# Normalising and splitting the attention output during the attention phase, through a DRAM staging tile, with matching buffer and slot changes

A Trainium2 kernel in Tile, reviewed for correctness before it was run.

## The reference

~~~python
import math
import jax, jax.numpy as jnp
from jax import lax
import numpy as np
D_MODEL = 1024
BATCH = 1
SEQ = 1024
DEPTH = 1
HEAD_DIM = 64
MIX_WIDTH = D_MODEL
A_HEADS = (MIX_WIDTH // 2) // HEAD_DIM
A_KV_HEADS = 2
A_GROUP = A_HEADS // A_KV_HEADS
B_HEADS = (MIX_WIDTH // 2) // HEAD_DIM
WINDOW = 128
BLOCK = 128
D_FF = 4 * D_MODEL
EPS = 1e-6
A_Q_W = A_HEADS * HEAD_DIM
A_KV_W = A_KV_HEADS * HEAD_DIM
B_W = B_HEADS * HEAD_DIM
IN_SPLITS = tuple(np.cumsum([A_Q_W, A_KV_W, A_KV_W, B_W, B_W, B_W]).tolist())
IN_WIDTH = A_Q_W + 2 * A_KV_W + 3 * B_W + B_HEADS
kernel_name = "hybrid_swa_sinks_fox_sqrelu"
def rmsnorm(x, g):
    x32 = x.astype(jnp.float32)
    y = x32 * lax.rsqrt(jnp.mean(x32 * x32, axis=-1, keepdims=True) + EPS)
    return (y * g.astype(jnp.float32)).astype(x.dtype)
def alibi_slopes(n):
    return jnp.exp2(-(8.0 / n) * (jnp.arange(n, dtype=jnp.float32) + 1.0))
def swa_sinks_attention(q, k, v, sinks):
    b, s, _, d = q.shape
    nb = s // BLOCK
    scale = 1.0 / math.sqrt(d)
    qb = q.reshape(b, nb, BLOCK, A_KV_HEADS, A_GROUP, d)
    pad = ((0, 0), (BLOCK, 0), (0, 0), (0, 0))
    kp = jnp.pad(k, pad).reshape(b, nb + 1, BLOCK, A_KV_HEADS, d)
    vp = jnp.pad(v, pad).reshape(b, nb + 1, BLOCK, A_KV_HEADS, d)
    kb = jnp.concatenate([kp[:, :-1], kp[:, 1:]], axis=2)
    vb = jnp.concatenate([vp[:, :-1], vp[:, 1:]], axis=2)
    scores = jnp.einsum('bnqkgd,bnskd->bnkgqs', qb, kb).astype(jnp.float32) * scale
    qpos = BLOCK + jnp.arange(BLOCK)
    kpos = jnp.arange(2 * BLOCK)
    dist = qpos[:, None] - kpos[None, :]
    band = (dist >= 0) & (dist < WINDOW)
    first_pad = (jnp.arange(nb) == 0)[:, None, None] & (kpos < BLOCK)[None, None, :]
    valid = band[None] & ~first_pad
    slopes = alibi_slopes(A_HEADS).reshape(A_KV_HEADS, A_GROUP)
    alibi = -slopes[:, :, None, None] * dist.astype(jnp.float32)[None, None]
    scores = scores + alibi[None, None]
    scores = jnp.where(valid[None, :, None, None], scores, -jnp.inf)
    sink = sinks.astype(jnp.float32).reshape(1, 1, A_KV_HEADS, A_GROUP, 1, 1)
    m = jnp.maximum(jnp.max(scores, axis=-1, keepdims=True), sink)
    p = jnp.exp(scores - m)
    denom = jnp.sum(p, axis=-1, keepdims=True) + jnp.exp(sink - m)
    p = (p / denom).astype(v.dtype)
    out = jnp.einsum('bnkgqs,bnskd->bnqkgd', p, vb)
    return out.reshape(b, s, A_HEADS, d)
def forgetting_attention(q, k, v, log_f):
    b, s, h, d = q.shape
    nb = s // BLOCK
    scale = 1.0 / math.sqrt(d)
    c = jnp.cumsum(log_f, axis=1)
    c_keys = jnp.transpose(c, (0, 2, 1))
    qb = jnp.moveaxis(q.reshape(b, nb, BLOCK, h, d), 1, 0)
    cb = jnp.moveaxis(c.reshape(b, nb, BLOCK, h), 1, 0)
    kpos = jnp.arange(s)
    def block_step(args):
        qi, ci, i = args
        sc = jnp.einsum('bqhd,bshd->bhqs', qi, k).astype(jnp.float32) * scale
        bias = jnp.transpose(ci, (0, 2, 1))[..., None] - c_keys[:, :, None, :]
        qpos = i * BLOCK + jnp.arange(BLOCK)
        causal = kpos[None, :] <= qpos[:, None]
        sc = jnp.where(causal[None, None], sc + bias, -jnp.inf)
        p = jax.nn.softmax(sc, axis=-1).astype(v.dtype)
        return jnp.einsum('bhqs,bshd->bqhd', p, v)
    out = lax.map(block_step, (qb, cb, jnp.arange(nb)))
    return jnp.moveaxis(out, 0, 1).reshape(b, s, h, d)
def setup_inputs(seed: int = 0) -> dict:
    key = jax.random.key(seed)
    ks = jax.random.split(key, 14)
    f32 = jnp.float32
    x = jax.random.normal(ks[0], (BATCH, SEQ, D_MODEL), f32)
    attn_norm_g = 1.0 + 0.02 * jax.random.normal(ks[1], (D_MODEL,), f32)
    w_in = jax.random.normal(ks[2], (D_MODEL, IN_WIDTH), f32) * D_MODEL ** -0.5
    b_forget = 2.0 + 0.5 * jax.random.normal(ks[3], (B_HEADS,), f32)
    q_norm_a = 1.0 + 0.02 * jax.random.normal(ks[4], (HEAD_DIM,), f32)
    k_norm_a = 1.0 + 0.02 * jax.random.normal(ks[5], (HEAD_DIM,), f32)
    sink_logits = 0.5 * jax.random.normal(ks[6], (A_HEADS,), f32)
    q_norm_b = 1.0 + 0.02 * jax.random.normal(ks[7], (HEAD_DIM,), f32)
    k_norm_b = 1.0 + 0.02 * jax.random.normal(ks[8], (HEAD_DIM,), f32)
    w_out = jax.random.normal(ks[9], (MIX_WIDTH, D_MODEL), f32) * MIX_WIDTH ** -0.5
    mlp_norm_g = 1.0 + 0.02 * jax.random.normal(ks[10], (D_MODEL,), f32)
    w_up = jax.random.normal(ks[11], (D_MODEL, D_FF), f32) * D_MODEL ** -0.5
    w_down = jax.random.normal(ks[12], (D_FF, D_MODEL), f32) * D_FF ** -0.5
    return {"x": x, "attn_norm_g": attn_norm_g, "w_in": w_in, "b_forget": b_forget,
            "q_norm_a": q_norm_a, "k_norm_a": k_norm_a, "sink_logits": sink_logits,
            "q_norm_b": q_norm_b, "k_norm_b": k_norm_b, "w_out": w_out,
            "mlp_norm_g": mlp_norm_g, "w_up": w_up, "w_down": w_down}
def reference(x, attn_norm_g, w_in, b_forget, q_norm_a, k_norm_a, sink_logits,
              q_norm_b, k_norm_b, w_out, mlp_norm_g, w_up, w_down):
    b, s, _ = x.shape
    for _layer in range(DEPTH):
        xn = rmsnorm(x, attn_norm_g)
        proj = jnp.einsum('bsd,de->bse', xn, w_in)
        qa, ka, va, qb, kb, vb, f_logit = jnp.split(proj, IN_SPLITS, axis=-1)
        qa = rmsnorm(qa.reshape(b, s, A_HEADS, HEAD_DIM), q_norm_a)
        ka = rmsnorm(ka.reshape(b, s, A_KV_HEADS, HEAD_DIM), k_norm_a)
        va = va.reshape(b, s, A_KV_HEADS, HEAD_DIM)
        out_a = swa_sinks_attention(qa, ka, va, sink_logits)
        qb = rmsnorm(qb.reshape(b, s, B_HEADS, HEAD_DIM), q_norm_b)
        kb = rmsnorm(kb.reshape(b, s, B_HEADS, HEAD_DIM), k_norm_b)
        vb = vb.reshape(b, s, B_HEADS, HEAD_DIM)
        log_f = jax.nn.log_sigmoid(f_logit.astype(jnp.float32) + b_forget.astype(jnp.float32))
        out_b = forgetting_attention(qb, kb, vb, log_f)
        mixed = jnp.concatenate([out_a.reshape(b, s, A_Q_W), out_b.reshape(b, s, B_W)], axis=-1)
        x = x + jnp.einsum('bse,ed->bsd', mixed, w_out)
        hn = rmsnorm(x, mlp_norm_g)
        hid = jnp.square(jax.nn.relu(jnp.einsum('bsd,df->bsf', hn, w_up)))
        x = x + jnp.einsum('bsf,fd->bsd', hid, w_down)
    return x
_drawn_inputs = setup_inputs
def setup_inputs(seed=0):
    import zlib
    import numpy as np
    out = dict(_drawn_inputs(seed))
    spreads = {}
    factors = {'attn_norm_g': 4.898,
     'q_norm_a': 8.0,
     'k_norm_a': 8.0,
     'q_norm_b': 8.0,
     'k_norm_b': 8.0,
     'mlp_norm_g': 8.97,
     'sink_logits': 8.0}
    for name, (base, spread) in spreads.items():
        noise = np.random.default_rng([zlib.crc32(name.encode()), seed]).standard_normal(out[name].shape)
        drawn = base * np.exp(spread * noise) if base else spread * noise
        out[name] = __import__('jax').numpy.asarray(drawn.astype(out[name].dtype))
    for name, factor in factors.items():
        out[name] = (out[name] * factor).astype(out[name].dtype)
    return out
~~~

## The kernel before

This version passed the check below.

Parts that the change does not touch are left out, as marked.

~~~python
import math
from contextlib import ExitStack, nullcontext
import concourse.bass as bass
import concourse.tile as tile
from concourse import mybir
from concourse._compat import with_exitstack
F32 = mybir.dt.float32
F32R = mybir.dt.float32r
BF16 = mybir.dt.bfloat16
AF = mybir.ActivationFunctionType
ALU = mybir.AluOpType
AX = mybir.AxisListType
PSUM = bass.MemoryType.PSUM
P = 128
D = 1024
S = 1024
KT = D // P
NT = S // P
HD = 64
NH = 8
FF = 4096
NF = FF // P
NJ = NF // 2
EPS = 1e-6
WN = 392
NW = 7
NWARM = 8
HPO = 8000
HPA = 5000
NU = 4
NS = 4
DEPTH = 2
ORDER_B = (0, 2, 1, 3)
ORDER_END = (1, 3, 0, 2)
PACE = (
    0, 0, 0, 0, 0, 0, 8, 10,
    9, 10, 11, 12, 13, 14, 15, 16,
    19, 20, 21, 22, 23, 24, 25, 26,
    27, 28, 29, 30, 31, 32, 33, 34,
    36, 38, 39, 41, 42, 43, 45, 46,
)
BIG = 1e30
@with_exitstack
def hybrid_layer(
    ctx: ExitStack,
    tc: tile.TileContext,
    xT: bass.AP,
    x: bass.AP,
    vecs: bass.AP,
    w_a0: bass.AP,
    w_a1: bass.AP,
    w_b: bass.AP,
    w_o: bass.AP,
    w_u: bass.AP,
    w_d: bass.AP,
    yT: bass.AP,
):
    nc = tc.nc
    def mm(out, lhsT, rhs, start, stop):
        return nc.tensor.matmul(out, lhsT, rhs, start=start, stop=stop)
    def split(hi, lo, src, hi_eng, lo_eng):
        if hi_eng is nc.scalar:
            hi_eng.copy(hi, src)
# ... lines 64 to 66 left out
    def rsqrt(pool, out, t, shape, tag):
        r0 = pool.tile(shape, F32, tag=tag + "r0", name="r0")
        u = pool.tile(shape, F32, tag=tag + "u", name="u")
        nc.scalar.activation(r0, t, AF.Ln)
        nc.scalar.activation(r0, r0, AF.Exp, scale=-0.5)
        nc.vector.tensor_tensor(out=u, in0=r0, in1=r0, op=ALU.mult)
        nc.vector.tensor_tensor(out=u, in0=u, in1=t, op=ALU.mult)
        nc.vector.tensor_scalar(
            out=u, in0=u, scalar1=-0.5, scalar2=1.5, op0=ALU.mult, op1=ALU.add
        )
        nc.vector.tensor_tensor(out=out, in0=r0, in1=u, op=ALU.mult)
    cp = ctx.enter_context(tc.tile_pool(name="cp", bufs=1))
    ident = cp.tile([P, P], F32, name="ident")
    nc.gpsimd.memset(ident, 0.0)
    nc.gpsimd.affine_select(
        out=ident, in_=ident, pattern=[[-1, P]], compare_op=ALU.not_equal,
        fill=1.0, base=0, channel_multiplier=1,
    )
    ident_b = cp.tile([P, P], BF16, name="ident_b")
    nc.vector.tensor_copy(ident_b, ident)
    ones1 = cp.tile([P, 1], F32, name="ones1")
    nc.vector.memset(ones1, 1.0)
    vt = cp.tile([P, 36], F32, name="vt")
# ... lines 90 to 92 left out
        vt[:, a:b] for a, b in ((0, 8), (8, 16), (16, 20), (20, 28), (28, 36))
    )
    nsnk = cp.tile([P, NH], F32, name="nsnk")
    nc.vector.tensor_scalar_mul(nsnk, snk, -1.0)
    gqk = cp.tile([P, 2], F32, name="gqk")
    for i in range(2):
        nc.vector.tensor_tensor(
            out=gqk[:, i : i + 1], in0=vec[:, 2 * i : 2 * i + 1],
            in1=vec[:, 2 * i + 1 : 2 * i + 2], op=ALU.mult,
        )
    nc.vector.tensor_scalar_mul(gqk, gqk, -0.25 / math.sqrt(HD))
    rstd = cp.tile([P, NT], F32, name="rstd")
    ep2 = cp.tile([P, NT], F32, name="ep2")
    rqk = cp.tile([P, NT, 6], F32, name="rqk")
    mix_d = tc.dram_tile([KT, P, S], F32, name="mix_d")
    part_d = tc.dram_tile([KT, P, S], F32, name="part_d")
    h_d = tc.dram_tile([KT, P, S], F32, name="h_d")
    hid_d = tc.dram_tile([7, NJ, P, 512], F32, name="hid_d")
    c_d = tc.dram_tile([NH, S], F32, name="c_d")
    rd_d = tc.dram_tile([2 * NH, S], F32, name="rd_d")
    nm_a, dn_a = (cp.tile([P, NH, NT], F32, name=name) for name in ("nm_a", "dn_a"))
    dn_b = [cp.tile([P, 2, NT], F32, name=f"dn_b{i}") for i in range(2)]
    st_in = ExitStack()
    xg_p = st_in.enter_context(tc.tile_pool(name="xg_p", bufs=1, side="left"))
    xh = xg_p.tile([P, KT, S], F32R, name="xh")
    xl = xg_p.tile([P, KT, S], F32R, name="xl")
    wp = st_in.enter_context(tc.tile_pool(name="wp", bufs=1, side="left"))
    at = ExitStack()
    ap1 = at.enter_context(tc.tile_pool(name="ap1", bufs=1, side="right"))
    ap2 = at.enter_context(tc.tile_pool(name="ap2", bufs=1, side="right"))
    maskd = ap2.tile([P, P], F32, tag="mt", name="maskd", bufs=2)
    nc.gpsimd.memset(maskd, 0.0)
    nc.gpsimd.affine_select(
        out=maskd, in_=maskd, pattern=[[-1, P]], compare_op=ALU.is_ge,
        fill=BIG, base=0, channel_multiplier=1,
    )
    mask_b = cp.tile([P, P], BF16, name="mask_b")
    nc.vector.tensor_copy(mask_b, maskd)
    qk_t = lambda name: ap1.tile([P, NT, 384], F32, tag="qk", name=name, bufs=2)
    def w_tiles():
        return [
            wp.tile([P, WN], dt, tag=tag, name=tag, bufs=n)
# ... lines 135 to 137 left out
    ps0 = st0.enter_context(tc.tile_pool(name="ps0", bufs=1, space=PSUM))
    qps = [ps0.tile([P, 512], F32, name=f"qps{t}") for t in range(NT)]
    warm = ap2.tile([P, 512], BF16, tag="u", name="warm", bufs=NU)
    nc.vector.memset(warm, 0.0)
    for _ in range(NWARM):
        mm(qps[7], warm[:, :P], warm, True, True)
    halves = [slice(c * 512, (c + 1) * 512) for c in range(2)]
    for k in range(KT):
        xr = ap2.tile([P, S], F32, tag="s", name="xr", bufs=NS)
        wr, wh, wl = w_tiles()
        nc.sync.dma_start(xr[:, halves[0]], xT[k * P : (k + 1) * P, halves[0]])
        nc.sync.dma_start(wr[:, :384], w_a0[:, k, :])
        nc.sync.dma_start(xr[:, halves[1]], xT[k * P : (k + 1) * P, halves[1]])
        split(wh[:, :384], wl[:, :384], wr[:, :384], nc.vector, nc.gpsimd if k else nc.vector)
        for cs in halves:
            nc.scalar.activation(xh[:, k, cs], xr[:, cs], AF.Copy, scale=ga[:, k : k + 1])
            nc.vector.scalar_tensor_tensor(
                out=xl[:, k, cs], in0=xr[:, cs], scalar=ga[:, k : k + 1],
                in1=xh[:, k, cs].bitcast(F32), op0=ALU.mult, op1=ALU.subtract,
            )
        passes = ((xh, wh), (xh, wl), (xl, wh))
# ... lines 159 to 162 left out
        for t, j in order:
            x_, w_ = passes[j]
            mm(
                qps[t][:, :384], x_[:, k, t * P : (t + 1) * P], w_[:, :384],
                k == 0 and j == 0, k == KT - 1 and j == 2,
            )
    q0 = qk_t("q0")
# ... lines 170 to 174 left out
    pa = psa.enter_context(tc.tile_pool(name="pa", bufs=1, space=PSUM, reuse_waits="tile"))
    psd = ExitStack()
    pd = psd.enter_context(tc.tile_pool(name="pd", bufs=2, space=PSUM, reuse_waits="tile"))
    def load_w(src, n):
        his, los = [], []
        for k in range(KT):
            wr, wh, wl = w_tiles()
            nc.sync.dma_start(wr[:, :n], src[:, k, :])
            with tc.high_priority(offset=HPO):
                split(wh[:, :n], wl[:, :n], wr[:, :n], nc.scalar, nc.gpsimd)
            his.append(wh)
            los.append(wl)
        return his, los
    def proj(w, n, t):
        his, los = w
        ps = pd.tile([P, 512], F32, tag="pd", name="ps")
        tsl = slice(t * P, (t + 1) * P)
        for k in range(KT):
            mm(ps[:, :n], xh[:, k, tsl], his[k][:, :n], k == 0, False)
            mm(ps[:, :n], xh[:, k, tsl], los[k][:, :n], False, False)
            mm(ps[:, :n], xl[:, k, tsl], his[k][:, :n], False, k == KT - 1)
        return ps
    def qknorm(x, nh, tlo, thi, r=None):
        n = thi - tlo
        w = nh * HD
        sq = ap2.tile([P, 1024], F32, tag="sq", name="sq", bufs=1)
        sqv = sq[:, : n * w].rearrange("p (t c) -> p t c", t=n)
        xv = x[:, tlo:thi, :w]
        nc.gpsimd.tensor_tensor(out=sqv, in0=xv, in1=xv, op=ALU.mult)
        ss, r0, u = (
            ap2.tile([P, 16], F32, tag=tag, name=tag, bufs=2)[:, : n * nh]
# ... lines 206 to 222 left out
        if r is None:
            rv = ap2.tile([P, 16], F32, tag="r", name="r", bufs=2)[:, : n * nh]
# ... lines 225 to 236 left out
    def split_v(src, name):
        v = ap1.tile([P, NT, P], F32R, tag="v", name=name, bufs=2)
# ... lines 239 to 248 left out
    def turn(x, col, w, c, name):
        pt = pa.tile([P, 512], F32, tag="tr", name=name, bufs=2)
# ... lines 251 to 257 left out
    def tiles_q_a(g, c):
        for j in range(2):
            qa[g, j, c] = ap2.tile([P, 2, 512], F32R, tag="q1", name=f"q1a{g}{j}", bufs=4)
# ... lines 261 to 267 left out
    def make_q_b(x, p):
        q1 = [ap2.tile([P, S], F32R, tag="q1", name=f"q1b{p}{h}", bufs=4) for h in range(2)]
# ... lines 270 to 276 left out
    k2_of = [ap2.tile([P, S], F32R, name=f"k2z{i}") for i in range(2)]
# ... lines 278 to 285 left out
    def make_k_a(x, col):
        k1 = [ap2.tile([P, S], F32R, tag="k1", name=f"k1a{g}", bufs=2) for g in range(2)]
# ... lines 288 to 293 left out
    def make_k_b(x, col, p, h):
        k1 = ap2.tile([P, S], F32R, tag="k1", name=f"k1b{p}{h}", bufs=2)
# ... lines 296 to 302 left out
    def evict_pt(pt, cols):
        hi = ap2.tile([P, 512], F32R, tag="pth", name="pth", bufs=2)
        lo = ap2.tile([P, 512], F32R, tag="ptl", name="ptl", bufs=2)
# ... lines 306 to 311 left out
    rt = cp.tile([P, NT], F32, name="rt")
    for t in range(NT):
        xq = ap2.tile([P, S], F32, tag="s", name="xq", bufs=NS)
# ... lines 315 to 323 left out
    z = ap2.tile([P, NT, NH], F32, name="z")
# ... lines 325 to 333 left out
    def forget_gates():
        zf = z.rearrange("p t h -> p (t h)")
        zt = ap2.tile([P, 4, NT * NH], F32, tag="sq", name="zt", bufs=1)
# ... lines 337 to 354 left out
        lft = ap2.tile([NH, S], F32, tag="s", name="lft", bufs=NS)
        cT = ap2.tile([NH, S], F32, tag="s", name="cT", bufs=NS)
        for c in range(2):
            pt = pa.tile([P, 512], F32, tag="tr", name="ptf", bufs=2)
# ... lines 359 to 361 left out
        onef = ap2.tile([NH, NT, P], F32, tag="bias", name="onef", bufs=2)
# ... lines 363 to 369 left out
        off = ap2.tile([NH, NT], F32, name="off")
# ... lines 371 to 392 left out
    ab = [ap2.tile([P, 4, 256], F32, tag="bias", name=f"ab{g}", bufs=2) for g in range(2)]
    dist = ap2.tile([P, 256], F32, tag="mt", name="dist", bufs=2)
    nc.gpsimd.iota(
        dist, pattern=[[-1, 256]], base=P, channel_multiplier=1,
        allow_small_or_imprecise_dtypes=True,
    )
    nc.gpsimd.affine_select(
        out=dist, in_=dist, pattern=[[-1, 256]], compare_op=ALU.is_ge, fill=BIG,
        base=P, channel_multiplier=1,
    )
    nc.gpsimd.affine_select(
        out=dist, in_=dist, pattern=[[1, 256]], compare_op=ALU.is_ge, fill=BIG,
        base=-1, channel_multiplier=-1,
# ... lines 406 to 408 left out
    def scores_a(g, i):
        lo = 0 if i else P
        kr = slice(max(i - 1, 0) * P, max(i - 1, 0) * P + 256)
        pts = [
            ap2.tile([P, 2, 256], F32, tag=("u", "s")[j], name=f"sa{j}", bufs=(NU, NS)[j])
# ... lines 414 to 416 left out
        for h in range(2):
            sp = pa.tile([P, 2, 256], F32, tag="sc", name="sp", bufs=2)
            for j in range(2):
                qs = qa[g, j, i // 4][:, h, (i % 4) * P : (i % 4 + 1) * P]
                mm(sp[:, j, :], qs, k1a[g][:, kr], True, False)
                pe = mm(sp[:, j, :], qs, k2_of[g][:, kr], False, True)
            for j in range(2):
                hh = 2 * j + h
# ... lines 425 to 438 left out
    def mix_a(pts, g, i):
        pv = pa.tile([P, 512], F32, tag="pv", name="pv", bufs=2)
        kbs = ([i - 1] if i else []) + [i]
        for n, kb in enumerate(kbs):
            tp = pa.tile([P, 512], F32, tag="tr", name="tpa", bufs=2)
            c0 = (kb - i + 1) * P
            for hh in range(4):
                nc.tensor.transpose(
                    tp[:, hh * P : (hh + 1) * P], pts[hh // 2][:, hh % 2, c0 : c0 + P], ident
                )
            hi, lo_ = evict_pt(tp, slice(0, 512))
            mm(pv, va[g][:, kb, :], hi, n == 0, False)
            mm(pv, va[g][:, kb, :], lo_, False, n == len(kbs) - 1)
        tmp = ap2.tile([HD, 512], F32, tag="cmb", name="tmp", bufs=1)
        nc.scalar.copy(tmp, pv[HD:, :])
        mt = ap2.tile([P, 2, P], F32, tag="mt", name="mta", bufs=2)
        hv = lambda a: a.rearrange("p (j h q) -> p h j q", j=2, h=2)
        for h in range(2):
            nc.vector.tensor_tensor(
                out=mt[h * HD : (h + 1) * HD], in0=hv(pv[:HD, :])[:, h], in1=hv(tmp)[:, h],
                op=ALU.add,
            )
        for j in range(2):
            nc.sync.dma_start(mix_d[2 * g + j, :, i * P : (i + 1) * P], mt[:, j, :])
    def inverse_to(first, dn, n):
        pt = pa.tile([P, 512], F32, tag="tr", name="ptn", bufs=2)
        nc.tensor.transpose(pt[: n * NT, :P], dn.rearrange("p h t -> p (h t)"), ident)
        rd = ap2.tile([NH * NT, P], F32, tag="rdt", name="rd", bufs=1)
        nc.vector.reciprocal(rd[: n * NT], pt[: n * NT, :P])
        nc.sync.dma_start(
            rd_d[first : first + n].rearrange("h (t q) -> (h t) q", q=P), rd[: n * NT]
        )
    def inverse_a():
        es = ap2.tile([P, NH, NT], F32, name="es")
        nc.vector.tensor_tensor(
            out=es, in0=nm_a, in1=snk.unsqueeze(2).to_broadcast([P, NH, NT]), op=ALU.add
        )
        nc.scalar.activation(es, es, AF.Exp)
        nc.vector.tensor_tensor(out=dn_a, in0=dn_a, in1=es, op=ALU.add)
        inverse_to(0, dn_a, NH)
    marks = []
    def paced():
        return tc.issue_after(marks[-1]) if marks else nullcontext()
    def project_b(p):
        got = {}
        def tile_t(t):
            if t == 0:
                got["w"] = load_w(w_b[p], 384)
                qkb[p] = qk_t(f"qkb{p}")
            qk = qkb[p]
            with paced():
                ps = proj(got["w"], 384, t)
            with tc.high_priority(offset=HPO):
                nc.scalar.copy(qk[:, t, :], ps[:, :384])
            if t % 4 == 3:
                with tc.high_priority(offset=HPA):
# ... lines 495 to 499 left out
    def prep_k(p, h):
        heads[p, "k1", h] = make_k_b(qkb[p], P, p, h)
        cb = ap2.tile([P, S], F32, tag="bias", name=f"cb{p}{h}", bufs=2)
        nc.sync.dma_start(cb, c_d[2 * p + h].partition_broadcast(P))
        heads[p, "cb", h] = cb
    def prep_v(p, h):
        c0 = 256 + h * HD
        heads[p, "v", h] = split_v(qkb[p][:, :, c0 : c0 + HD], f"vb{p}{h}")
    def scores_b(p, qp, h):
        q1, k1, k2, cb = heads[p, "q"][h], heads[p, "k1", h], k2_of[h], heads[p, "cb", h]
        probs = []
        for i in (2 * qp, 2 * qp + 1):
            nk = (i + 1) * P
            pr = ap2.tile(
# ... lines 514 to 516 left out
            nm = ap2.tile([P, 4], F32, tag="nm", name="nmb", bufs=4)
            dn = ap2.tile([P, 4], F32, tag="dn", name="dnb", bufs=4)
            qs = q1[:, i * P : (i + 1) * P]
            for c in range((nk + 511) // 512):
                n = min(512, nk - c * 512)
                ne = max(n, 256)
                ks = slice(c * 512, c * 512 + ne)
                sp = pa.tile([P, 512], F32, tag="sc", name="spb", bufs=2)
                last = (c + 1) * 512 >= nk
                mm(sp[:, :ne], qs, k1[:, ks], True, False)
                mm(sp[:, :ne], qs, k2[:, ks], False, not last)
                if last:
                    pe = mm(sp[:, n - P : n], ident_b, mask_b, False, True)
                nc.vector.tensor_tensor_reduce(
                    out=pr[:, c * 512 : c * 512 + n], in0=sp[:, :n],
# ... lines 532 to 545 left out
            else:
                nc.gpsimd.tensor_tensor(
                    out=pr[:, :nk], in0=pr[:, :nk],
                    in1=dn[:, 1:2].to_broadcast([P, nk]), op=ALU.mult,
                )
        marks.append(pe.ins)
        return probs
    def mix_b(probs, p, qp, h):
        r = slice(h * HD, (h + 1) * HD)
        pv = pa.tile([P, 512], F32, tag="pv", name="pvb", bufs=2)
        for b in range(qp + 1):
            tp = pa.tile([P, 512], F32, tag="tr", name="tpb", bufs=2)
            diag = b == qp
            for qi in range(2):
                for par in range(2):
# ... lines 561 to 566 left out
                    )
            hi, lo = evict_pt(tp, slice(P if diag else 0, 512))
            if diag:
                nc.gpsimd.memset(hi[:, :P].bitcast(F32), 0.0)
                nc.gpsimd.memset(lo[:, :P].bitcast(F32), 0.0)
            hv = hi.rearrange("p (q k c) -> p q k c", q=2, k=2)
            lv = lo.rearrange("p (q k c) -> p q k c", q=2, k=2)
            pvo = pv[:, :256].rearrange("p (q c) -> p q c", q=2)
            for par in range(2):
                st = heads[p, "v", h][:, 2 * b + par, :]
                mm(pvo, st, hv[:, :, 1 - par, :], b == 0 and par == 0, False)
                mm(pvo, st, lv[:, :, 1 - par, :], False, diag and par == 1)
        tmp = ap2.tile([HD, 512], F32, tag="cmb", name="tmpb", bufs=1)
        nc.scalar.copy(tmp[:, :256], pv[HD:, :256])
        mt = ap2.tile([P, 256], F32, tag="mt", name="mtb", bufs=2)
        nc.vector.tensor_tensor(out=mt[r, :], in0=pv[:HD, :256], in1=tmp[:, :256], op=ALU.add)
        ms = slice(qp * 256, (qp + 1) * 256)
        if p < 3:
            nc.sync.dma_start(mix_d[4 + p, r, ms], mt[r, :])
        else:
            split(mh[7][r, ms], ml[7][r, ms], mt[r, :], nc.scalar, nc.vector)
    qkb = {}
    mh, ml = {}, {}
    pend = []
    def prep(f, *a):
        with tc.high_priority(offset=HPA):
            return f(*a)
    def drain(n):
        while len(pend) > n:
            prep(pend.pop(0))
    def unit(score, mix):
        got = prep(score)
        pend.append(lambda: mix(got))
        drain(DEPTH)
    fillers = []
    def fill(rest=False):
        while fillers and (rest or fillers[0][0] <= len(marks)):
            fillers.pop(0)[1]()
# ... lines 605 to 620 left out
            if (g, i) in ((0, 4), (1, 0)):
                tiles_q_a(1, g)
                for j in range(2):
                    prep(make_q_a, 1, g, j)
            fill()
    def heads_b(p):
        for u in range(8):
            qp, h = (ORDER_END if p == 3 and u > 3 else ORDER_B)[u % 4], u // 4
            unit(lambda: scores_b(p, qp, h), lambda got, qp=qp, h=h: mix_b(got, p, qp, h))
            if u == DEPTH:
                prep(prep_v, p, 1)
                if p:
                    prep(inverse_to, 6 + 2 * p, dn_b[(p - 1) % 2], 2)
                else:
                    prep(inverse_a)
            ahead(p + 1, u)
            fill()
    pda = ExitStack()
    o = {}
    def slot(tag, name, shape, dt=F32, pool="zl"):
        return o[pool].tile([P] + shape, dt, tag=tag, name=name, bufs=1)
    def out_start():
        st_in.close()
        psd.close()
        o["zl"] = ctx.enter_context(
            tc.tile_pool(name="zl", bufs=1, side="left", reuse_waits="tile")
        )
        o["pm0"] = pda.enter_context(
            tc.tile_pool(name="pm0", bufs=1, space=PSUM, reuse_waits="tile")
        )
        mix_tiles(7)
        for e in range(4):
            load_mix(e)
    MIX = {7: "m0", 0: "m1", 1: "m2", 2: "m3", 3: "m4", 4: "m1", 5: "m2", 6: "m3"}
    def mix_tiles(e):
        m = slot(MIX[e], f"mix{e}", [2, S], F32R)
        mh[e], ml[e] = m[:, 0, :], m[:, 1, :]
    def load_mix(e):
        mix_tiles(e)
        m = slot(f"w{5 + e % 2}", "mix", [S])
        nc.sync.dma_start(ml[e].bitcast(F32), mix_d[e])
        for h in range(2):
            nc.sync.dma_start(m[rows_of[h], :], rd_d[2 * e + h].partition_broadcast(HD))
        nc.vector.tensor_tensor(out=m, in0=ml[e].bitcast(F32), in1=m, op=ALU.mult)
        split(mh[e], ml[e], m, nc.scalar, nc.gpsimd)
    nout = [0]
    def out_weights(dt, e0):
        i = nout[0] = nout[0] + 1
        wr = o["zl"].tile([P, 4, P], F32, tag="wor", name="wor", bufs=2)
        nc.sync.dma_start(wr, w_o[dt][:, e0 : e0 + 4, :])
        w = slot(f"w{i % 2}", "wos", [2, 4, P], F32R)
        split(w[:, 0], w[:, 1], wr, nc.scalar, nc.gpsimd)
        return w[:, 0], w[:, 1]
    def out_products(ps, w, es):
        wh, wl = w
        for e in es:
            j = e % 4
            for c in range(2):
                cs = slice(c * 512, (c + 1) * 512)
                mm(ps[c], wh[:, j, :], mh[e][:, cs], j == 0, False)
                mm(ps[c], wh[:, j, :], ml[e][:, cs], False, False)
            for c in range(2):
                cs = slice(c * 512, (c + 1) * 512)
                mm(ps[c], wl[:, j, :], mh[e][:, cs], False, j == 3)
    def first_banks():
        return [o["pm0"].tile([P, 512], F32, tag=f"m{c}", name=f"po{c}") for c in range(2)]
    def out_first(dt):
        xt = slot(f"w{2 + dt % 2}", "xt", [S])
        nc.sync.dma_start(xt, xT[dt * P : (dt + 1) * P, :])
        w = out_weights(dt, 0)
        ps = first_banks()
        with paced():
            out_products(ps, w, range(4))
        t = slot("w4", "pc", [S])
        for c in range(2):
            cs = slice(c * 512, (c + 1) * 512)
            nc.scalar.copy(t[:, cs], ps[c])
            nc.gpsimd.tensor_tensor(out=xt[:, cs], in0=xt[:, cs], in1=t[:, cs], op=ALU.add)
        nc.sync.dma_start(part_d[dt], xt)
    for p in range(4):
        fillers += [(PACE[8 * p + t], f) for t, f in enumerate(project_b(p))]
    fillers.append((0, out_start))
    fillers += [(PACE[32 + dt], lambda dt=dt: out_first(dt)) for dt in range(KT)]
    fillers += [(0, lambda: load_mix(4)), (0, lambda: load_mix(5))]
    fill()
# ... lines 706 to 718 left out
    o["zr"] = ctx.enter_context(
        tc.tile_pool(name="zr", bufs=1, side="right", reuse_waits="tile")
    )
    UP = (1, 2, 3, 6, 7, 5, 4)
    bh, bl = {}, {}
    for i, n in enumerate(UP):
        bh[n] = slot(f"c{2 * i}", f"bh{n}", [4, 512], F32R, "zr")
        bl[n] = slot(f"c{2 * i + 1}", f"bl{n}", [4, 512], F32R, "zr")
    rr = o["zr"].tile([P, S], F32, name="rr")
    left, right = slice(0, 512), slice(512, 1024)
    part = {}
    def h_split(n, t, src, gain):
        hi, lo = bh[n][:, t, :], bl[n][:, t, :]
        nc.scalar.activation(hi, src, AF.Copy, scale=gain)
        nc.vector.scalar_tensor_tensor(
            out=lo, in0=src, scalar=gain, in1=hi.bitcast(F32), op0=ALU.mult, op1=ALU.subtract
        )
    def out_finish(dt, ps):
        t, gain = dt % 4, gm[:, dt : dt + 1]
        h = slot(f"w{2 + dt // 4}", "h", [S])
        nc.sync.dma_start(h, part_d[dt])
        for c, cs in enumerate((left, right)):
            nc.vector.tensor_tensor(out=h[:, cs], in0=ps[c], in1=h[:, cs], op=ALU.add)
        nc.sync.dma_start(h_d[dt], h)
        if dt < 4:
            h_split(1, t, h[:, left], gain)
            ts = part["t"] = slot("r1", "ts", [4, 512])
            b12 = part["b12"] = slot("w4", "b12", [512])
            nc.scalar.activation(b12, h[:, right], AF.Copy, scale=gain)
            nc.vector.scalar_tensor_tensor(
                out=ts[:, 0], in0=h[:, left], scalar=gain, in1=b12, op0=ALU.mult, op1=ALU.subtract
            )
            return
# ... lines 752 to 758 left out
        ):
            nc.vector.scalar_tensor_tensor(
                out=ts[:, i], in0=h[:, q], scalar=gain, in1=other, op0=ALU.mult, op1=op
            )
        for i, n, eng in (
            (1, 6, nc.gpsimd), (2, 7, nc.vector), (0, 5, nc.gpsimd), (3, 4, nc.vector)
        ):
            split(bh[n][:, t], bl[n][:, t], ts[:, i], nc.scalar, eng)
    out_finish(0, po_first)
    pda.close()
    psa.close()
    pm = ctx.enter_context(tc.tile_pool(name="pm", bufs=1, space=PSUM, reuse_waits="tile"))
    bank = lambda name: pm.tile([P, 512], F32, tag="m", name=name, bufs=8)
# ... lines 772 to 778 left out
    def plus(out, a, b, eng=nc.vector):
        eng.tensor_tensor(out=out, in0=a, in1=b, op=ALU.add)
    nw = [4]
    def w_slot(name, shape, dt=F32):
        nw[0] = (nw[0] + 1) % NW
        return slot(f"w{nw[0]}", name, shape, dt)
    raws = {}
    def up_load(j):
        raws[j] = slot(f"r{j % 2}", "wur", [2, KT, P])
        for i in range(2):
            nc.sync.dma_start(raws[j][:, i], w_u[j + i * NJ])
    def up(j):
        if j + 1 < NJ:
            up_load(j + 1)
        raw = raws.pop(j)
        s = slot(("m4", "m0")[j % 2], "wus", [4, 4, P])
        a11, a12, a21, a22 = raw[:, 0, :4], raw[:, 0, 4:], raw[:, 1, :4], raw[:, 1, 4:]
        plus(s[:, 0], a21, a22)
        minus(s[:, 1], s[:, 0], a11)
        minus(s[:, 2], a11, a21)
        minus(s[:, 3], a12, s[:, 1])
        src = {1: a11, 2: a12, 3: s[:, 3], 4: a22, 5: s[:, 0], 6: s[:, 1], 7: s[:, 2]}
        m = {}
        for n in UP:
            w = w_slot("wu", [2, 4, P], F32R)
            split(w[:, 0], w[:, 1], src[n], nc.scalar, nc.vector if n in (2, 6, 5) else nc.gpsimd)
            m[n] = bank(f"pu{n}")
            for k in range(4):
                mm(m[n], w[:, 0, k], bh[n][:, k], k == 0, False)
                mm(m[n], w[:, 0, k], bl[n][:, k], False, False)
                mm(m[n], w[:, 1, k], bh[n][:, k], False, k == 3)
            if n == 1:
                u = slot("m1", "u", [4, 512])
                b = slot("m2", "hb", [4, 512])
                nc.scalar.copy(u[:, 0], m[1])
            if n == 2:
# ... lines 815 to 826 left out
    def up_end(j, b):
        nc.scalar.activation(b, b, AF.Relu)
        nc.scalar.activation(b, b, AF.Square)
        t = slot("m3", "ht", [4, 512])
        b11, b21, b22, b12 = (b[:, i] for i in range(4))
        minus(t[:, 0], b11, b12)
        plus(t[:, 1], b22, t[:, 0])
        minus(t[:, 2], b22, b12)
        minus(t[:, 3], b21, t[:, 1])
        nc.sync.dma_start(hid_d[0:3, j].rearrange("n p c -> p n c"), b[:, :3])
        nc.sync.dma_start(hid_d[3:7, j].rearrange("n p c -> p n c"), t)
    HID = {1: 0, 2: 1, 3: 2, 5: 3, 6: 4, 7: 5, 4: 6}
    tmp = lambda name, n: o["zr"].tile([P, n], F32, tag="tmp", name=name, bufs=1)
    def square_of(dt):
        for cs in (left, right):
            t = rr[:, cs] if dt == 0 else tmp("sq", 512)
            nc.sync.dma_start(t, h_d[dt][:, cs])
            nc.scalar.activation(t, t, AF.Square)
            if dt:
                plus(rr[:, cs], rr[:, cs], t)
    def mean_square():
        ones = tmp("ones", P)
        nc.vector.memset(ones, 1.0)
        for c in range(2):
            cs = slice(c * 512, (c + 1) * 512)
            pr = bank("pms")
            mm(pr, ones, rr[:, cs], True, True)
            nc.vector.tensor_scalar(
                out=rr[:, cs], in0=pr, scalar1=1.0 / D, scalar2=EPS, op0=ALU.mult, op1=ALU.add
            )
            nc.vector.reciprocal(rr[:, cs], rr[:, cs])
    G = 4
    NG = NJ // G
    PHASES = (
        ((1, 7), ("a11", "a21")),
        ((6, 3), ("a22", "a21", "a11", "a12")),
        ((4, 5), ("a22", "a21")),
        ((2,), ("a12",)),
    )
    STEPS = [(f, g) for f in range(len(PHASES)) for g in range(NG)]
    SETS = (("r0", "m4"), ("r1", "m0"), ("m1", "m2"))
    FIRST = (("r0", "m4"), ("c10", "c11"), ("r1", "m0"), ("c12", "c13"))
    NC = 10
    blocks, banks = {}, {}
    ncs, nset = [0], [0]
    def down_load(i):
        f, g = STEPS[i]
        for name in PHASES[f][1]:
            a = blocks[i, name] = slot(f"c{ncs[0] % NC}", "wd" + name, [G, 512], F32, "zr")
            ncs[0] += 1
            n, m = int(name[1]) - 1, int(name[2]) - 1
            r0 = (g * G + m * NJ) * P
            nc.sync.dma_start(
                a, w_d[r0 : r0 + G * P, n * 512 : (n + 1) * 512].rearrange("(j p) d -> p j d", p=P)
            )
    def down_set():
        i = nset[0]
        nset[0] += 1
        return [
            slot(tag, name, [2, 2, 512], F32R, "zr" if tag[0] == "c" else "zl")
            for tag, name in zip(FIRST[i] if i < len(FIRST) else SETS[i % 3], ("hx", "wx"))
        ]
    def down(i):
# ... lines 890 to 895 left out
        for ci in range(2):
            c = slice(2 * ci, 2 * ci + 2)
            q = {name: t[:, c] for name, t in a.items()}
            if f == 0:
# ... lines 900 to 911 left out
            for n in products:
                ps = banks[n]
                raw = w_slot("hr", [2, 512])
                j0 = g * G + 2 * ci
                nc.sync.dma_start(raw, hid_d[HID[n], j0 : j0 + 2].rearrange("j p c -> p j c"))
                x, w = down_set()
                split(x[:, 0], x[:, 1], raw, nc.scalar, nc.vector)
                own = n != products[0] or len(products) == 1 and ci
                split(w[:, 0], w[:, 1], src[n], nc.scalar, nc.vector if own else nc.gpsimd)
                for d in range(4):
                    ds_ = slice(d * P, (d + 1) * P)
                    for k in range(2):
                        first, end = g + ci + k == 0, (g, ci, k) == (NG - 1, 1, 1)
                        mm(ps[d], w[:, 0, k, ds_], x[:, 0, k], first, False)
                        mm(ps[d], w[:, 0, k, ds_], x[:, 1, k], False, False)
                        mm(ps[d], w[:, 1, k, ds_], x[:, 0, k], False, end)
                if (g, ci) == (NG - 1, 1):
                    finish(n, ps)
    sums = {}
    def sum_of(name, i):
        t = sums[name] = slot(f"c{NC + i}", name, [4, 512], F32, "zr")
        return t
    def h_add(c, dt, cs):
        h = slot("m3", "hy", [4, 512])
        nc.sync.dma_start(h, h_d[dt : dt + 4, :, cs].rearrange("t p s -> p t s"))
        r = rr[:, cs].unsqueeze(1).to_broadcast([P, 2, 512])
        for d in (slice(0, 2), slice(2, 4)):
            nc.vector.tensor_tensor(out=c[:, d], in0=c[:, d], in1=r, op=ALU.mult)
            plus(c[:, d], c[:, d], h[:, d])
    def h_sum(c, dt, cs):
        h_add(c, dt, cs)
        nc.sync.dma_start(
            yT[dt * P : (dt + 4) * P, cs].rearrange("(t p) s -> p t s", p=P), c
        )
    def finish(n, ps):
# ... lines 947 to 952 left out
        for d in range(4):
            if n in (1, 7):
                (nc.scalar.copy if n == 1 else nc.vector.tensor_copy)(t[:, d], ps[d])
            elif n == 6:
                plus(t[:, d], ps[d], sums["m1"][:, d])
            elif n == 3:
                m7 = sums["m7"][:, d]
# ... lines 960 to 966 left out
            else:
                y = sums["m1"][:, d]
                nc.vector.tensor_tensor(out=ps[d], in0=ps[d], in1=rr[:, left], op=ALU.mult)
                plus(y, ps[d], y)
                nc.sync.dma_start(yT[d * P : (d + 1) * P, left], y)
        if n == 5:
            h_sum(sums["c21"], 4, left)
            h_sum(sums["m7"], 4, right)
            h_sum(sums["m16"], 0, right)
            h_add(sums["m1"], 0, left)
    up_load(0)
    for j in range(NJ):
        end = up(j)
        if j < NJ - 1:
            end()
        if 1 <= j <= KT:
            square_of(j - 1)
        if j == KT + 1:
            mean_square()
    down_load(0)
# ... lines 987 to 992 left out
_INS = ["xT", "x", "vecs", "w_a0", "w_a1", "w_b", "w_o", "w_u", "w_d"]
def _layout(x, attn_norm_g, w_in, b_forget, q_norm_a, k_norm_a, sink_logits,
            q_norm_b, k_norm_b, w_out, mlp_norm_g, w_up, w_down):
    import numpy as np
    c = np.ascontiguousarray
    rows = lambda w: w.reshape(KT, P, -1).transpose(1, 0, 2)
    cols = lambda g: np.asarray(g).reshape(KT, P).T
    two = lambda g: np.concatenate([g, g]).reshape(P, 1)
    rep = lambda g: np.broadcast_to(np.asarray(g).reshape(1, NH), (P, NH))
# ... lines 1002 to 1005 left out
    arrays = {
# ... lines 1007 to 1013 left out
        "w_a1": rows(np.concatenate([qa[:, P:], w_in[:, 2304:]], axis=1)),
        "w_b": np.stack([
            rows(np.concatenate([pair(qb, p), pair(kb, p), pair(vb, p)], axis=1))
            for p in range(4)
        ]),
        "w_o": np.asarray(w_out).reshape(KT, P, KT, P).transpose(2, 1, 0, 3),
        "w_u": np.asarray(w_up).reshape(KT, P, NF, P).transpose(2, 1, 0, 3),
        "w_d": np.asarray(w_down),
    }
    return {n: c(a) for n, a in arrays.items()}
def kernel(**inputs):
    import numpy as np
    import concourse.bacc as bacc
    from concourse.bass_utils import run_bass_kernel_spmd
    nc = bacc.Bacc(
        "TRN2", target_bir_lowering=False, num_devices=1, dynamic_dma_scratch_size=4096
    )
    laid = _layout(**inputs)
    arrays, args = {}, []
    for name in _INS:
        a = laid[name]
        arrays[f"in_{name}_dram"] = a
        args.append(
            nc.dram_tensor(f"in_{name}_dram", a.shape, mybir.dt.from_np(a.dtype), kind="ExternalInput").ap()
        )
    args.append(nc.dram_tensor("out_0_dram", (D, S), F32, kind="ExternalOutput").ap())
    with tile.TileContext(nc, schedule_with_timeline_sim=True) as tc:
        hybrid_layer(tc, *args)
    r = run_bass_kernel_spmd(nc, [arrays], core_ids=[0])
    y = np.asarray(r.results[0]["out_0_dram"])
    return np.ascontiguousarray(y.T).reshape(1, S, D)
~~~

## The change

The output projection needs each 128-row block of the mixed attention result multiplied by its inverse denominators and split into two float32r parts. That work moves out of `load_mix`, where it stood directly ahead of the projection, into `split_mix`, which runs between attention units chosen by `SPLITS` and stores both parts in `mixs_d`. `load_mix` then becomes one DMA of an already split pair. The small `mixr`, `mixn` and `mixs` buffers are paid for partly by a smaller DMA scratch, and the `m0`/`m4` slots swap roles in the up and down projections.

~~~diff
--- before.py
+++ after.py
@@ -38,8 +38,9 @@
     19, 20, 21, 22, 23, 24, 25, 26,
     27, 28, 29, 30, 31, 32, 33, 34,
     36, 38, 39, 41, 42, 43, 45, 46,
 )
+SPLITS = ((0, 4), (0, 7), (1, 1), (1, 4), (1, 6), (2, 5), (3, 5))
 BIG = 1e30
 @with_exitstack
 def hybrid_layer(
     ctx: ExitStack,
@@ -104,8 +105,9 @@
     rstd = cp.tile([P, NT], F32, name="rstd")
     ep2 = cp.tile([P, NT], F32, name="ep2")
     rqk = cp.tile([P, NT, 6], F32, name="rqk")
     mix_d = tc.dram_tile([KT, P, S], F32, name="mix_d")
+    mixs_d = tc.dram_tile([KT - 1, 2, P, S], F32, name="mixs_d")
     part_d = tc.dram_tile([KT, P, S], F32, name="part_d")
     h_d = tc.dram_tile([KT, P, S], F32, name="h_d")
     hid_d = tc.dram_tile([7, NJ, P, 512], F32, name="hid_d")
     c_d = tc.dram_tile([NH, S], F32, name="c_d")
@@ -475,8 +477,21 @@
         )
         nc.scalar.activation(es, es, AF.Exp)
         nc.vector.tensor_tensor(out=dn_a, in0=dn_a, in1=es, op=ALU.add)
         inverse_to(0, dn_a, NH)
+    def split_mix(e):
+        for c in range(2):
+            cs = slice(c * 512, (c + 1) * 512)
+            m, q = (ap2.tile([P, 512], F32, tag=n, name=n, bufs=1) for n in ("mixr", "mixn"))
+            hl = ap2.tile([P, 2, 512], F32R, tag="mixs", name="mixs", bufs=1)
+            nc.sync.dma_start(m, mix_d[e][:, cs])
+            for h in range(2):
+                nc.sync.dma_start(q[rows_of[h], :], rd_d[2 * e + h, cs].partition_broadcast(HD))
+            nc.vector.tensor_tensor(out=m, in0=m, in1=q, op=ALU.mult)
+            split(hl[:, 0], hl[:, 1], m, nc.scalar, nc.gpsimd)
+            nc.sync.dma_start(
+                mixs_d[e][:, :, cs].rearrange("c p s -> p c s"), hl.bitcast(F32)
+            )
     marks = []
     def paced():
         return tc.issue_after(marks[-1]) if marks else nullcontext()
     def project_b(p):
@@ -585,9 +600,9 @@
             nc.sync.dma_start(mix_d[4 + p, r, ms], mt[r, :])
         else:
             split(mh[7][r, ms], ml[7][r, ms], mt[r, :], nc.scalar, nc.vector)
     qkb = {}
-    mh, ml = {}, {}
+    mh, ml, mixt = {}, {}, {}
     pend = []
     def prep(f, *a):
         with tc.high_priority(offset=HPA):
             return f(*a)
@@ -632,8 +647,10 @@
                 if p:
                     prep(inverse_to, 6 + 2 * p, dn_b[(p - 1) % 2], 2)
                 else:
                     prep(inverse_a)
+            if (p, u) in SPLITS:
+                split_mix(SPLITS.index((p, u)))
             ahead(p + 1, u)
             fill()
     pda = ExitStack()
     o = {}
@@ -652,18 +669,13 @@
         for e in range(4):
             load_mix(e)
     MIX = {7: "m0", 0: "m1", 1: "m2", 2: "m3", 3: "m4", 4: "m1", 5: "m2", 6: "m3"}
     def mix_tiles(e):
-        m = slot(MIX[e], f"mix{e}", [2, S], F32R)
+        m = mixt[e] = slot(MIX[e], f"mix{e}", [2, S], F32R)
         mh[e], ml[e] = m[:, 0, :], m[:, 1, :]
     def load_mix(e):
         mix_tiles(e)
-        m = slot(f"w{5 + e % 2}", "mix", [S])
-        nc.sync.dma_start(ml[e].bitcast(F32), mix_d[e])
-        for h in range(2):
-            nc.sync.dma_start(m[rows_of[h], :], rd_d[2 * e + h].partition_broadcast(HD))
-        nc.vector.tensor_tensor(out=m, in0=ml[e].bitcast(F32), in1=m, op=ALU.mult)
-        split(mh[e], ml[e], m, nc.scalar, nc.gpsimd)
+        nc.sync.dma_start(mixt[e].bitcast(F32), mixs_d[e].rearrange("c p s -> p c s"))
     nout = [0]
     def out_weights(dt, e0):
         i = nout[0] = nout[0] + 1
         wr = o["zl"].tile([P, 4, P], F32, tag="wor", name="wor", bufs=2)
@@ -790,9 +802,9 @@
     def up(j):
         if j + 1 < NJ:
             up_load(j + 1)
         raw = raws.pop(j)
-        s = slot(("m4", "m0")[j % 2], "wus", [4, 4, P])
+        s = slot(("m0", "m4")[j % 2], "wus", [4, 4, P])
         a11, a12, a21, a22 = raw[:, 0, :4], raw[:, 0, 4:], raw[:, 1, :4], raw[:, 1, 4:]
         plus(s[:, 0], a21, a22)
         minus(s[:, 1], s[:, 0], a11)
         minus(s[:, 2], a11, a21)
@@ -863,10 +875,10 @@
         ((4, 5), ("a22", "a21")),
         ((2,), ("a12",)),
     )
     STEPS = [(f, g) for f in range(len(PHASES)) for g in range(NG)]
-    SETS = (("r0", "m4"), ("r1", "m0"), ("m1", "m2"))
-    FIRST = (("r0", "m4"), ("c10", "c11"), ("r1", "m0"), ("c12", "c13"))
+    SETS = (("r0", "m0"), ("r1", "m4"), ("m1", "m2"))
+    FIRST = (("r0", "m0"), ("c10", "c11"), ("r1", "m4"), ("c12", "c13"))
     NC = 10
     blocks, banks = {}, {}
     ncs, nset = [0], [0]
     def down_load(i):
@@ -1025,9 +1037,9 @@
     import numpy as np
     import concourse.bacc as bacc
     from concourse.bass_utils import run_bass_kernel_spmd
     nc = bacc.Bacc(
-        "TRN2", target_bir_lowering=False, num_devices=1, dynamic_dma_scratch_size=4096
+        "TRN2", target_bir_lowering=False, num_devices=1, dynamic_dma_scratch_size=2048
     )
     laid = _layout(**inputs)
     arrays, args = {}, []
     for name in _INS:
~~~

## The check

The check is the build for the chip, then a run in the instruction-level simulator with its race detector on. The run must end, and the outputs must be finite and agree with the reference within bounds. The ways it can end:

A. it passes
B. a data race: two accesses to the same memory (SBUF, PSUM or DRAM) that nothing orders, a PSUM bank conflict among them
C. a semaphore race: a wait that different increments can meet, or an increment or clear that is not ordered with a wait and can change what the wait sees
D. deadlock or hang: instructions wait on each other for ever, whether the build finds the cycle, the simulator stops, or the run times out
E. NaN or inf turns up in an output or on the way
F. wrong values: finite, but they differ from the reference by more than the check allows
G. a read of memory that was never written or still holds another tile's data, or an access out of bounds
H. the build refuses the kernel: no space, an operand or instruction that the hardware rules do not allow, or a check of the builder such as low-precision accumulation
I. the chip stops the program with an error

## The review, before the run

**Producers of `split_mix(e)`, by trip.** It reads `mix_d[e]` and `rd_d[2e]`, `rd_d[2e+1]`. With `DEPTH = 2`, the last two mixes of a phase are emitted in units 0 and 1 of the next `heads_b`.
- For e=0..3, all `mix_a` stores precede (0,2), where `prep(inverse_a)` writes `rd_d[0:8]`. The splits come at (0,4), (0,7), (1,1) and (1,4).
- For e=4, p=0 is drained at (1,1). `inverse_to(8, ...)` runs at (1,2), and the split at (1,6).
- For e=5, rows 10 and 11 are written at (2,2), and the split is at (2,5).
- For e=6, rows 12 and 13 are written at (3,2), and the split is at (3,5).

Every read follows its writes in code, and Tile orders accesses to DRAM tiles.

**Consumers of `mixs_d`.** `out_start` follows the last `project_b` filler, at `PACE[31] = 34` marks. That is 16 A units plus 18 B units, the end of (2,1). It loads e=0..3, the last of them stored at (1,4).
- `load_mix(4)` and `load_mix(5)` follow `out_first(7)` at 46 marks, which is (3,5). Their splits are at (1,6) and (2,5).
- The call for e=6 is in omitted lines. It takes slot `m3`, which `out_first(7)` still reads as block 2, so it likely comes after that call. `split_mix(6)` stands before `fill()` in that same unit, so the order holds.

**New single-buffer tags.** `m` is filled by one DMA. `q` is filled by two half-partition DMAs that cover all 128 rows. `hl` has both halves written by `split` before its store. Each is first written in code order, and the second half of the `c` loop waits for the first half's last reader. No cycle appears. The code runs without `prep`, so it only loses priority.

**Shapes and dtypes.** `mixs_d[e]` is `[2, P, S]`, rearranged to `[P, 2, S]` to match `mixt[e]`. The column-sliced store is `[P, 2, 512]` against `hl`. Both DMAs use `bitcast(F32)`, so no cast is requested. The Trainium skill's "DMA: Bandwidth & Descriptors" allows casts only on the GpSimd path, so the bitcast is needed on `nc.sync`, and it is present.

**float32r operands filled by DMA.** `mh`/`ml` are now last written through a float32 view. The stored values were already rounded by `split`. The old kernel also wrote `ml[e].bitcast(F32)` by DMA, and `mix_b` still memsets `hi[:, :P].bitcast(F32)` before a float32r matmul. A build rule against such writers would probably have fired earlier.

**Slot swap.** `wus` now uses `m0` for even j and `m4` for odd j. Step j=14 leaves `r0`/`m0`, and j=15 leaves `r1`/`m4`. `FIRST` and `SETS` pair them the same way. At j=0, `m0` waits for block 7's last out product, which is earlier in code. That costs time at most.

**PSUM.** No bank or accumulation flag changes.

**Numerics.** The multiply, the rounding and the subtraction are the same as before. The trip through DRAM is bit-exact.

**Space, least trusted.** The new tags cost 2048 + 2048 + 4096 = 8192 bytes per partition. The scratch gives back 2048, so about 6 KiB must have been spare.
- From the visible tiles: `cp` about 2.2 KB, `xh`/`xl` 65536, `ap1` 32768, `ap2` about 84000 before and 92200 after.
- The skill's "SBUF — State Buffer" gives 224 KiB active per partition. Less 2048, that is 227328, which leaves about 34.6 KB for `wp`. At 1568 bytes a tile that is 22 tiles.
- Sixteen are needed for eight `wh` and eight `wl`. Up to six more fit, but the counts are in omitted lines.
- The later phases are smaller: `zl` is 90112 and `zr` about 120.8 KB, plus `cp`.

The reduced scratch looks like a figure fitted to this budget. Every visible DMA is issued from `nc.sync`, which does not use the software descriptor ring, so 2048 should suffice.

Chances: A 83%, B 1%, C 1%, D 2%, E 1%, F 2%, G 2%, H 7%, I 1%.

Forecast: A

## The result

The version passed the check. It also gave the right result on a Trainium2 chip.

## An earlier try

An earlier version of this change produced NaN or inf:

~~~text
NonfiniteError: mixs_d_82 has 262144 nan elements, 100%
~~~

From that version to this one:

~~~diff
--- before.py
+++ after.py
@@ -33,18 +33,19 @@
 ORDER_B = (0, 2, 1, 3)
 ORDER_END = (1, 3, 0, 2)
 PACE = (
     0, 0, 0, 0, 0, 0, 8, 10,
     9, 10, 11, 12, 13, 14, 15, 16,
     19, 20, 21, 22, 23, 24, 25, 26,
     27, 28, 29, 30, 31, 32, 33, 34,
     36, 38, 39, 41, 42, 43, 45, 46,
 )
+SPLITS = ((0, 4), (0, 7), (1, 1), (1, 4), (1, 6), (2, 5), (3, 5))
 BIG = 1e30
 @with_exitstack
 def hybrid_layer(
     ctx: ExitStack,
     tc: tile.TileContext,
     xT: bass.AP,
     x: bass.AP,
     vecs: bass.AP,
     w_a0: bass.AP,
@@ -641,23 +642,20 @@
         for u in range(8):
             qp, h = (ORDER_END if p == 3 and u > 3 else ORDER_B)[u % 4], u // 4
             unit(lambda: scores_b(p, qp, h), lambda got, qp=qp, h=h: mix_b(got, p, qp, h))
             if u == DEPTH:
                 prep(prep_v, p, 1)
                 if p:
                     prep(inverse_to, 6 + 2 * p, dn_b[(p - 1) % 2], 2)
                 else:
                     prep(inverse_a)
-            if u == 5:
-                if p:
-                    split_mix(3 + p)
-            if 0 < p < 3 and u in (1, 6):
-                split_mix(2 * p - 2 + (u == 6))
+            if (p, u) in SPLITS:
+                split_mix(SPLITS.index((p, u)))
             ahead(p + 1, u)
             fill()
     pda = ExitStack()
     o = {}
     def slot(tag, name, shape, dt=F32, pool="zl"):
         return o[pool].tile([P] + shape, dt, tag=tag, name=name, bufs=1)
     def out_start():
         st_in.close()
         psd.close()
~~~

## Which parts matter

Each of these was run through the same check:

- the change without its part at lines 660 to 794 (from `m = slot(f"w{5 + e % 2}", "mix", [S])`) of the kernel before: passed the check

## Why

**Code order at the staging tile.** The new hazard is a read of `mixs_d[e]` that the code issues before the write. Tile derives its order from code order. A load traced before the store therefore gets no edge that makes it wait for the data.

The load sits in `out_start`, which runs `load_mix(e)` for e=0..3. Its filler has pace 0 and follows the last `project_b` tile, whose pace is `PACE[31] = 34`. With 16 A units and one mark per unit, 34 marks are reached in `heads_b(2)` at u=1 (16 + 16 + 2).

`SPLITS` places blocks 0 to 3 at (0, 4), (0, 7), (1, 1) and (1, 4). The last of these falls at mark 29 (16 + 8 + 5), so all four stores precede the loads in code.

**The earlier try decides this.** It called `split_mix(2 * p - 2 + (u == 6))` for p of 1 and 2:
- Block 0 fell at (1,1) and block 1 at (1,6).
- Block 2 fell at (2,1), just ahead of the `fill()` in that unit.
- Block 3 fell at (2,6), five units after the loads.

The message "mixs_d_82 has 262144 nan elements, 100%" fits. One block is 2 × 128 × 1024 = 262144 elements, and all of it was unwritten. Between that try and this version only the placement of the `split_mix` calls and the `SPLITS` table differ.

**Later blocks.** `load_mix(4)` and `load_mix(5)` are reached at 46 marks, which is (3,5). Their splits are at (1,6) and (2,5). Block 6 is split at (3,5), ahead of `fill()`. Its load is in omitted lines, so its exact place is not visible, but the run passed.

**Inputs of `split_mix`.** With `DEPTH = 2`, the last two mixes of a phase come out in units 0 and 1 of the next `heads_b`. The inverse denominators come at `u == DEPTH`, through `prep(inverse_a)` or `prep(inverse_to, 6 + 2 * p, ...)`. The splits read them from unit 4 at p=0, and from units 6, 5 and 5 for blocks 4 to 6. A split at (1,1) for block 4 would precede `rd_d[8:10]` in code and would read unwritten rows (not run).

**Values.** The product and the `split` are the same operations as before. The pair goes out through `hl.bitcast(F32)` and comes back through `mixt[e].bitcast(F32)`, so neither DMA casts. Without the bitcast on the load, its float32r destination would ask for a cast on `nc.sync` (not run).

**Slot roles.** The run without lines 660 to 794 restores the old body of `load_mix` and the old `wus` order, while `SETS` and `FIRST` stay swapped. It passed. With the old `load_mix`, the `m0`/`m4` swap therefore need not be made in both places for correctness; Tile waits for whichever slot is held. The same run shows that `split_mix`, its three buffers and the smaller scratch do no harm when nothing reads `mixs_d`.

**Not settled.** No run keeps `dynamic_dma_scratch_size=4096` with the new buffers, so whether the reduction was needed is open. No timing is shown, so the gain from the move and from the slot swap is open too.

## On a chip

The result states that this version also gave the right output on a Trainium2 chip, so correctness there rests on that run. The new store and load of `mixs_d` depend on a completion wait: the Trainium skill's "DMA: Bandwidth & Descriptors" says that sharing an engine or a queue does not order a DMA that reads what an earlier DMA wrote. Speed on the chip is not shown.

## The review in hindsight

The forecast was right, and the deciding step was counting marks to place the consumer: "That is 16 A units plus 18 B units, the end of (2,1). It loads e=0..3, the last of them stored at (1,4)." The same count applied to the earlier try puts block 3 at (2,6), after the load, which is what the NaN report shows.

The review also said of the slot swap "That costs time at most". The run with the old `wus` order beside the new `SETS` and `FIRST` supports that the swap is not a correctness matter.

One small gap is in the space check. "The later phases are smaller" adds `zl`, `zr` and `cp`, but skips the stretch after `out_start` in which `zl` lives beside `ap1` and `ap2`. By the review's own sizes the left side there is 90112 bytes. That replaces 65536 for `xh`/`xl` plus at least 16 `wp` tiles of 1568 bytes, or 90624, so the conclusion stands.

## What to carry to other kernels

When work moves from a consumer into an earlier stage through a DRAM tile, list the code position of every block's store and of every block's load, and compare them block by block. If fillers driven by a pace table trigger the loads, convert the pace into loop trips first. A schedule that serves blocks 0 to 2 in time can still leave block 3 unwritten, and a NaN count equal to one block's size suggests that one whole block was read before its store; the code positions then show which block.
